# One layer: three sequence mixers, output projection, squared-ReLU MLP, final norm

A Trainium2 kernel in Tile, and a series of changes to it. Each change is traced through the code, then its result is given.

The kernel runs one layer over 512 positions of width 2048: it projects the input with `w_in`, runs stick-breaking, gated-linear and sliding-window mixers, projects with `w_out`, and applies an MLP with a squared ReLU. Float32 operands of the larger products are split into a rounded `F32R` part and a residual, and TensorE accumulates their products in one-bank PSUM tiles. Most of the large products use a seven-product Strassen schedule (`strassen`), whose partial sums VectorE and ScalarE fold into SBUF tiles. Mixer outputs pass through the DRAM tiles `dmix`, and the down-projection operands pass through `dS`. Every tile comes from a pool with a fixed slot count per tag, and the waits between engines and DMAs are generated from the tracked reads and writes of each tile.

## The inputs

The reference program's inputs, by name, type and shape:

~~~text
x: float32 [1, 512, 2048]
norm_mix: float32 [1, 2048]
w_in: float32 [1, 2048, 5136]
swa_sinks: float32 [1, 12]
rel_bias: float32 [32, 12]
gla_gate_w: float32 [1, 16, 384]
gla_gate_b: float32 [1, 384]
gla_norm: float32 [1, 192]
swa_out_norm: float32 [1, 768]
sb_out_norm: float32 [1, 512]
w_out: float32 [1, 2048, 2048]
norm_mlp: float32 [1, 2048]
w_mlp_in: float32 [1, 2048, 8192]
w_mlp_out: float32 [1, 8192, 2048]
norm_final: float32 [2048]
~~~

## The kernel

This version passes the check below. Parts that the changes do not touch are left out, as marked.

~~~python
import math
from contextlib import ExitStack, nullcontext
import numpy as np
import concourse.bass as bass
import concourse.tile as tile
from concourse import mybir
from concourse._compat import with_exitstack
F32 = mybir.dt.float32
F32R = mybir.dt.float32r
BF16 = mybir.dt.bfloat16
I32 = mybir.dt.int32
AF = mybir.ActivationFunctionType
ALU = mybir.AluOpType
AX = mybir.AxisListType
P = 128
SEQ = 512
NT = SEQ // P
DM = 2048
DFF = 8192
HD = 64
SWA_H = 12
SWA_KV = 4
GLA_H = 4
DK = 96
DV = 192
LR = 16
SB_H = 8
EPS = 1e-6
NEG = -1e30
O_AQ, O_AK, O_AV = 0, 768, 1024
O_BQ, O_BK, O_BV, O_BR, O_LR = 1280, 1664, 2048, 2816, 3584
O_CQ, O_CK, O_CV = 3600, 4112, 4624
# ... lines 33 to 54 left out
def trunk(ctx, tc, x, norm_mix, w_in, sinks, rel_bias, gate_w, gate_b, gla_norm,
          swa_norm, sb_norm, w_out, norm_mlp, w1, w2, norm_final, hconst, honehot, out):
    nc = tc.nc
    V, S, G, T = nc.vector, nc.scalar, nc.gpsimd, nc.tensor
    S.preload_act_table_set("natural_log_exp_and_others")
    cst = ctx.enter_context(tc.tile_pool(name="cst", bufs=1))
    wp = ctx.enter_context(tc.tile_pool(name="wp", bufs=2))
    tp4 = ctx.enter_context(tc.tile_pool(name="tp4", bufs=4))
    sm = ctx.enter_context(tc.tile_pool(name="sm", bufs=4))
    dp = ctx.enter_context(tc.tile_pool(name="dp", bufs=1, space=bass.MemoryType.DRAM))
    pg = ctx.enter_context(tc.tile_pool(name="pg", bufs=4, space=bass.MemoryType.PSUM))
    pz = ctx.enter_context(tc.tile_pool(name="pz", bufs=4, space=bass.MemoryType.PSUM))
    def bcast(src, n, parts=P):
        return src.rearrange("(o n) -> o n", o=1).broadcast_to([parts, n])
    ident = cst.tile([P, P], F32, name="ident")
    nc.sync.dma_start(ident, hconst[:, 0:P])
    mhalf = cst.tile([P, 4], F32, name="mhalf")
    V.memset(mhalf, -0.5)
    def rsqrt_mean(ss, n, width):
        v = sm.tile([P, n], F32, tag=f"v{n}", name="v")
        V.tensor_scalar(out=v, in0=ss, scalar1=1.0 / width, scalar2=EPS, op0=ALU.mult, op1=ALU.add)
        r = sm.tile([P, n], F32, tag=f"r{n}", name="r")
        G.tensor_tensor(out=r, in0=v, in1=mhalf[:, :n], op=ALU.pow)
        return r
    def split_psum(ps_ap, hi_ap, lo_ap):
        S.activation(hi_ap, ps_ap, AF.Copy)
        V.tensor_tensor(out=lo_ap, in0=ps_ap, in1=hi_ap.bitcast(F32), op=ALU.subtract)
    def weights(segs, first=True):
        parts = []
        with tc.high_priority() if first else nullcontext():
            raw = wp.tile([P, 4, 512], F32, tag="raw", name="raw", bufs=2)
# ... lines 86 to 90 left out
            for half in range(2):
                part = raw[:, 2 * half : 2 * half + 2]
                hi = wp.tile([P, 2, 512], F32R, tag="whi", name="whi", bufs=3)
                lo = wp.tile([P, 2, 512], F32R, tag="wlo", name="wlo", bufs=3)
# ... lines 95 to 97 left out
        return parts
    def products(ps, stat, mov, first, last):
        (sh, sl), (mh, ml) = stat, mov
        T.matmul(ps, lhsT=sh, rhs=mh, start=first, stop=False)
        T.matmul(ps, lhsT=sh, rhs=ml, start=False, stop=False)
        T.matmul(ps, lhsT=sl, rhs=mh, start=False, stop=last)
    def gemm_block(groups, acts, orient, evac, ahead=None):
        banks = []
        ng = len(groups)
        for gi, segs in enumerate(groups):
            wt = ahead(gi) if ahead else weights(segs)
            ah, al = acts[gi]
            for j in range(4):
                if gi == 0:
                    banks.append(pg.tile([P, 512], F32, tag="acc", name="acc"))
# ... lines 113 to 125 left out
    def bank(name):
        if nbank[0] < 0:
            if name != "Y":
                return pg.tile([P, 512], F32, tag="acc", name=name)
            nbank[0] = 4
        ring = [(pg, "acc")] * 4 + [(pz, "z")] * 4
        pool, tag = ring[nbank[0] % 8]
        nbank[0] += 1
        return pool.tile([P, 512], F32, tag=tag, name=name)
    def add(out_, a, b, eng=G):
        eng.tensor_tensor(out=out_, in0=a, in1=b, op=ALU.add)
    def sub(out_, a, b, eng=G):
        eng.tensor_tensor(out=out_, in0=a, in1=b, op=ALU.subtract)
    ORDER = ("A11", "S1", "S2", "A12", "S3", "S4", "A22")
    ORDER0 = ("A11", "A12", "S1", "S2", "S4", "S3", "A22")
    split = [None, None]
    def t_operands(quad, order, ahead=True, before=None):
        b11, b12, b21, b22 = ([quad(i, j, h) for h in range(2)] for i in (1, 2) for j in (1, 2))
        shape = [P, b11[0].shape[1], b11[0].shape[2]]
        def diff(o, a, b):
            for h in range(2):
                sub(o[h], a[h], b[h], V)
        src = {"A11": b11, "S1": b12, "S2": b12, "A12": b21, "S3": b11, "S4": b22, "A22": b21}
        for p in order:
            if before:
                before(p)
            with tc.high_priority() if ahead else nullcontext():
                res = []
                for half in src[p]:
                    hi = wp.tile(shape, F32R, tag="whi", name="whi", bufs=3)
                    lo = wp.tile(shape, F32R, tag="wlo", name="wlo", bufs=3)
                    split[:] = (S.activation(hi, half, AF.Copy).ins,
                                V.tensor_tensor(out=lo, in0=half, in1=hi.bitcast(F32), op=ALU.subtract).ins)
                    res.append((hi, lo))
                if p == "A11":
                    diff(b12, b12, b11)
                elif p == "S1":
                    diff(b12, b22, b12)
                elif p == "S2":
                    diff(b11, b12, b11)
                if p == max("S2", "A12", key=order.index):
                    diff(b21, b21, b12)
            yield p, res
    def raw_tiles(srcs, more):
        res = []
        with tc.high_priority():
            for i, ap in enumerate(srcs):
                raw = (wp, more)[i // 2].tile([P, 4, 512], F32, tag="raw", name="raw", bufs=2)
                nc.sync.dma_start(raw, ap.rearrange("(k p) n -> p k n", p=P))
                res.append(raw)
        return res
    def strassen(quad, sops, mm, nb, after, order=ORDER, before=None, by_rows=False, ahead=True, beside=None):
        X = Y = Z = None
        for p, wt in t_operands(quad, order, ahead, before):
            if beside:
                with tc.issue_after(split[0]), tc.issue_after(split[1]):
                    beside(order.index(p))
            if p == "A11":
                X = dst = [bank("X") for _ in range(nb)]
            elif p == "S1":
                Z = dst = [bank("Z") for _ in range(nb)]
            elif p == "A12":
                Y = dst = [bank("Y") for _ in range(nb)]
            else:
                dst = Z if p == "S4" else X
            starts = p in ("A11", "S1", "A12")
            for us in ((0,), (1,)) if by_rows and p == order[-1] else ((0, 1),):
                for h in range(2):
                    mm(dst, sops[p], wt[h], h, h == 0 and starts, us)
                after(p, X, Y, Z, us)
    ph1 = ExitStack()
    hp = ph1.enter_context(tc.tile_pool(name="hp", bufs=4, side="right"))
    pre = ExitStack()
    so = pre.enter_context(tc.tile_pool(name="so", bufs=1))
    px = ExitStack()
    xp = px.enter_context(tc.tile_pool(name="xp", bufs=1))
    def new_h(name):
        return (hp.tile([P, 4, 512], F32R, tag="hh", name=name + "h"),
                hp.tile([P, 4, 512], F32R, tag="hl", name=name + "l"))
    def t4k(name, shape):
        return tp4.tile(list(shape), F32, tag="t", name=name)
    def sa(name, shape=(P, 512), dt=F32):
        return ps.tile(list(shape), dt, tag="sa", name=name, bufs=6)
    def sb(name, shape=(P, 384), dt=F32):
        return p0.tile(list(shape), dt, tag="sb", name=name, bufs=6)
    def own(tag, bufs, name, shape=(P, 512), dt=F32):
        pool = ps if tag in ("raw2", "qkh", "v", "bias") else p0 if tag == "bqk" else pr if tag == "stage" else p1
        return pool.tile(list(shape), dt, tag=tag, name=name, bufs=bufs)
    def raw2(name):
        return own("raw2", 3, name)
    def qkh(name, shape=(P, 512), dt=F32):
        return own("qkh", 6, name, shape, dt)
    def stage(name):
        return own("stage", 3, name)
    def cv_stage(name):
        return so.tile([P, 512], F32, tag="cv", name=name, bufs=3)
    def values(name):
        return own("v", 2, name, (P, NT, HD))
    def junk():
        return tp4.tile([P, 512], BF16, tag="junk", name="junk", bufs=2)
    def kgroups(cols):
        return [[w_in[g * 512 : (g + 1) * 512, a:b] for a, b in cols] for g in range(4)]
    gT = cst.tile([P, 16], F32, name="gT")
    nc.sync.dma_start(gT, norm_mix)
    hT = [new_h(f"hT{q}") for q in range(4)]
    ssq = sm.tile([P, NT, 4], F32, tag="ssq", name="ssq")
    cv_groups = kgroups([(O_CV, O_CV + 512)])
    cv_weights = {}
    for q in range(4):
        xs = []
        for t in range(NT):
            xt = xp.tile([P, 512], F32, tag="xt", name="xt", bufs=16)
# ... lines 238 to 241 left out
        for a in range(4):
            tp = pz.tile([P, 512], F32, tag="z", name="tp")
# ... lines 244 to 251 left out
    ss4 = sm.tile([P, NT], F32, tag="ss4", name="ss4")
    V.reduce_sum(ss4, ssq, axis=AX.X)
    rt = cst.tile([P, NT], F32, name="rt")
    V.tensor_copy(rt, rsqrt_mean(ss4, NT, DM))
    R = cst.tile([P, SEQ], F32, name="R")
    ones = t4k("ones", (P, P))
    V.memset(ones, 1.0)
    def spread_rows():
        rp_ = pz.tile([P, 512], F32, tag="z", name="rps")
        for t in range(NT):
            diag = t4k("diag", (P, P))
            V.tensor_scalar_mul(diag, ident, rt[:, t : t + 1])
            T.matmul(rp_[:, t * P : (t + 1) * P], lhsT=ones, rhs=diag, start=True, stop=True)
        V.tensor_copy(R, rp_)
    dmix = {k: dp.tile([SEQ, w], F32, name=f"dmix{k}") for k, w in ((1536, 512), (0, 512), (512, 256), (768, 256), (1024, 512))}
    ev = [0]
    def scale_out(dst, src, scale):
        ev[0] += 1
        if ev[0] % 2 == 0:
            S.activation(dst, src, AF.Copy, scale=scale)
        else:
            V.tensor_scalar_mul(dst, src, scale)
    def copy_out(dst, src):
        ev[0] += 1
        if ev[0] % 2 == 0:
            S.copy(dst, src)
        else:
            V.tensor_copy(dst, src)
    def ev_rows(dst, stage=stage):
        def f(j, ps):
            tl = stage("rows")
            scale_out(tl, ps, rt[:, j : j + 1])
            nc.sync.dma_start(dst(j), tl)
        return f
    def ev_cols(dst):
        def f(j, ps):
            tl = stage("cols")
            V.tensor_tensor(out=tl, in0=ps, in1=R, op=ALU.mult)
            nc.sync.dma_start(dst[j], tl)
        return f
    def pipeline(items, stages, between=None):
        state = [dict() for _ in items]
        for step in range(len(items) + len(stages) - 1):
            if between and step in between:
                between[step]()
            for si in range(len(stages) - 1, -1, -1):
                k = step - si
                if 0 <= k < len(items):
                    with tc.high_priority() if si < 2 else nullcontext():
                        stages[si](state[k], *items[k])
    QS = HD ** -0.5
    dcv = dp.tile([SEQ, 512], F32, name="dcv")
    dcq, dck = ([dp.tile([P, SEQ], F32, name=f"{n}{j}") for j in range(4)] for n in ("dcq", "dck"))
    def cv_ahead(gi):
        return cv_weights[gi] if gi in cv_weights else weights(cv_groups[gi])
    def h_operands(g):
# ... lines 308 to 311 left out
        def whole(name):
            t = tp4.tile([P, 4, 256], F32, tag="t", name=name)
            hi, lo, _ = sops[name]
            add(t, hi.bitcast(F32), lo.bitcast(F32), V)
            return t
        def parts(name, t):
            hi, lo = (so.tile([P, 4, 256], F32R, tag="s", name=n, bufs=8) for n in ("sh", "sl"))
            S.activation(hi, t, AF.Copy)
            V.tensor_tensor(out=lo, in0=t, in1=hi.bitcast(F32), op=ALU.subtract)
            sops[name] = hi, lo, None
# ... lines 322 to 334 left out
    bdram = dp.tile([SWA_H, P, 384], F32, name="bdram")
    def t5_bias():
        rb = so.tile([33, SWA_H], F32, name="rb")
        nc.sync.dma_start(rb[0:32], rel_bias)
        V.memset(rb[32:33], 1.0)
        oh = so.tile([33, 384], F32, name="oh")
        nc.sync.dma_start(oh, honehot)
        bps = pz.tile([P, 512], F32, tag="z", name="bps")
        T.matmul(bps[:SWA_H, :384], lhsT=rb, rhs=oh, start=True, stop=True)
        bv_sb = so.tile([SWA_H, 384], F32, name="bv_sb")
# ... lines 345 to 349 left out
    so2 = pre.enter_context(tc.tile_pool(name="so2", bufs=1, reuse_waits="tile"))
    hops.append(h_operands(1))
    cqk = [so2.tile([P, 4, 512], F32, name=f"cqk{n}") for n in range(2)]
    for g in range(2):
        sops = hops[g]
        raws = raw_tiles([w_in[k : k + 512, c : c + 512] for k in (g * 1024, g * 1024 + 512) for c in (O_CQ, O_CK)], so2)
        def quad(i, j, h):
            return raws[2 * (i - 1) + j - 1][:, 2 * h : 2 * h + 2]
        def mm(dst, s, wt, h, start, rows):
            (sh, sl, _), (wh, wl) = s, wt
            for u in rows:
                for j in range(2):
                    js = slice((2 * u + j) * P, (2 * u + j + 1) * P)
                    o = dst[u][:, j * 256 : (j + 1) * 256]
                    for k in range(2):
# ... lines 365 to 367 left out
                        T.matmul(o, lhsT=wl[:, k, js], rhs=sh[:, kc], start=False, stop=h == 1 and k == 1, skip_group_check=True)
        def after(p, X, Y, Z, rows):
            bk, th, nh, first = {"A11": (X, 0, 0, 1), "S1": (Z, 1, 1, 1), "S2": (X, 0, 1, 1), "A12": (Y, 0, 0, 0),
                                 "S3": (X, 1, 1, 0), "S4": (Z, 0, 1, 0), "A22": (X, 1, 0, 1)}[p]
            for u in rows:
                a = cqk[nh][:, 2 * u : 2 * u + 2, th * 256 : (th + 1) * 256]
                b = bk[u].rearrange("p (j q) -> p j q", j=2)
                if g == 0 and first:
                    S.copy(a, b)
                else:
                    V.tensor_tensor(out=a, in0=b, in1=a, op=ALU.add)
            if g and p in ("S4", "A22"):
                for u in rows:
                    for j in (2 * u, 2 * u + 1):
                        a = cqk[nh][:, j]
                        (V if p == "A22" else G).tensor_tensor(out=a, in0=a, in1=R, op=ALU.mult)
                        nc.sync.dma_start((dcq, dck)[nh][j], a)
# ... lines 385 to 389 left out
    p0 = ph1.enter_context(tc.tile_pool(name="p0", bufs=1, reuse_waits="tile"))
    ps = ph1.enter_context(tc.tile_pool(name="ps", bufs=1, reuse_waits="tile"))
    pr = ph1.enter_context(tc.tile_pool(name="pr", bufs=1, reuse_waits="tile"))
    p1 = ph1.enter_context(tc.tile_pool(name="p1", bufs=1, reuse_waits="tile"))
    con = p1.tile([P, 2 * P + 2], F32, name="con")
# ... lines 395 to 400 left out
    identb = p0.tile([P, P], BF16, name="identb")
    negb = p0.tile([P, P], BF16, name="negb")
    V.tensor_copy(identb, ident)
    V.tensor_copy(negb, negf)
    sinkb = ps.tile([P, SWA_H], F32, name="sinkb")
    nc.sync.dma_start(sinkb, bcast(sinks, SWA_H))
    ggla = p1.tile([P, DV], F32, name="ggla")
    nc.sync.dma_start(ggla, bcast(gla_norm, DV))
    gw2 = p1.tile([33, 384], F32, name="gw2")
# ... lines 410 to 412 left out
    def twice(src):
        raw = raw2("raw2")
        for u in range(2):
            nc.sync.dma_start(raw[u * HD : (u + 1) * HD], src)
        return raw
    def split_q(raw):
        qh = qkh("qh", dt=F32R)
        S.activation(qh, raw, AF.Copy, scale=QS)
        hi = slice(HD, P)
        V.scalar_tensor_tensor(out=qh[hi], in0=raw[hi], scalar=QS, in1=qh[hi].bitcast(F32),
                               op0=ALU.mult, op1=ALU.subtract)
        return qh
    def split_k(raw):
        kh = qkh("kh", dt=F32R)
        kl = qkh("kl", dt=F32R)
        S.activation(kh, raw, AF.Copy)
        V.tensor_tensor(out=kl, in0=raw, in1=kh.bitcast(F32), op=ALU.subtract)
        return kh, kl
    def qk(z, qh, qs, k, ks, last=True):
        kh, kl = k
        T.matmul(z, lhsT=qh[:, qs], rhs=kh[:, ks], start=True, stop=False, skip_group_check=True)
        T.matmul(z, lhsT=qh[:, qs], rhs=kl[:, ks], start=False, stop=last, skip_group_check=True)
    hd, oC = {}, {}
    oc = [t4k("oc", (P, 2, 512)) for _ in range(2)]
    def sb_load(st, h, i):
        if i == 0:
            rows = slice(h % 2 * HD, h % 2 * HD + HD)
            v = values("cv")
            hd[h] = [twice(dcq[h // 2][rows]), twice(dck[h // 2][rows]), v]
            nc.sync.dma_start(v, dcv[:, h * HD : (h + 1) * HD].rearrange("(j p) d -> p j d", p=P))
    def sb_split(st, h, i):
        if i == 0:
            q, k, v = hd[h]
            hd[h] = split_q(q), split_k(k), v
    def sb_logits(st, h, i):
        n = (i + 1) * P
        m = max(n, 256)
        z = st["z"] = pz.tile([P, 512], F32, tag="z", name="z")
# ... lines 451 to 467 left out
    def sb_transpose(st, h, i):
        n = (i + 1) * P
        tp = pz.tile([P, 512], F32, tag="z", name="wtp")
        for j in range(i + 1):
            T.transpose(out=tp[:, j * P : (j + 1) * P], in_=st["c"][:, j * P : (j + 1) * P], identity=ident)
        wT = st["wT"] = sa("wT")
        copy_out(wT[:, :n], tp[:, :n])
    def sb_values(st, h, i):
        u = h % 2
        if i == 0 and u == 0:
            oC[h // 2] = pz.tile([P, 512], F32, tag="z", name="oC")
# ... lines 479 to 492 left out
    ss = sm.tile([P, NT], F32, tag="ss4", name="ss4")
# ... lines 494 to 500 left out
    dsil = [dp.tile([P, 768], F32, name=f"dsil{t}") for t in range(NT)]
    dav = dp.tile([SEQ, 256], F32, name="dav")
# ... lines 503 to 513 left out
    def ev_avr(j, ps):
        a = own("avst", 1, "av", (P, 256))
        S.activation(a, ps[:, :256], AF.Copy, scale=rt[:, j : j + 1])
        nc.sync.dma_start(dav[j * P : (j + 1) * P], a)
        silu_rows(j, ps[:, 256:], 0)
    gemm_block(kgroups([(O_AV, O_AV + 256), (O_BR, O_BR + 256)]), hT, "A", ev_avr)
    def ev_br(j, ps):
        for u in range(2):
            silu_rows(j, ps[:, u * 256 : (u + 1) * 256], 256 + u * 256)
# ... lines 523 to 528 left out
    lps = pz.tile([P, 512], F32, tag="z", name="lps")
# ... lines 530 to 533 left out
    blr = p0.tile([33, 512], F32, tag="blr", name="blr")
    V.memset(blr[32:33], 1.0)
    V.tensor_tensor(out=blr[0:32], in0=lps[0:32], in1=R[0:32], op=ALU.mult)
    dbc = [[dp.tile([P, 512], F32, name=f"dbc{i}{t}") for t in range(NT)] for i in range(3)]
    def b_block(i):
        gemm_block(kgroups([(O_BQ + i * 512, O_BQ + (i + 1) * 512)]), hT, "A", ev_rows(lambda j: dbc[i][j]))
# ... lines 540 to 552 left out
    def gl_load(st, t):
        st["bq"], st["bk"] = b_rows("bqk", "bq", t, 0), b_rows("bqk", "bk", t, 384)
    def gl_gates(st, t):
        ts = slice(t * P, (t + 1) * P)
        zp = pz.tile([P, 512], F32, tag="z", name="gate")
# ... lines 558 to 564 left out
        bp = pz.tile([P, 512], F32, tag="z", name="bcum")
# ... lines 566 to 571 left out
        lp = pz.tile([P, 512], F32, tag="z", name="blater")
# ... lines 573 to 576 left out
        dec = st["dec"] = sm.tile([P, 8], F32, tag="dec", name="dec")
        S.activation(dec[:DK], lp[:DK, 384:392], AF.Exp)
        G.tensor_tensor(out=ke, in0=st["bk"], in1=ke, op=ALU.mult)
    def gl_scores(st, t):
        if t:
            load_v(st, t)
        for nm in ("qd", "ki"):
            tp = pz.tile([P, 512], F32, tag="z", name="gtp")
# ... lines 585 to 588 left out
        sp = pz.tile([P, 512], F32, tag="z", name="sp")
# ... lines 590 to 595 left out
    def load_v(st, t):
        st["bv"] = b_rows("bv", "bva", t, 768), b_rows("bv", "bvb", t, 1152)
    def gl_values(st, t):
# ... lines 599 to 602 left out
        for c in range(2):
# ... lines 604 to 608 left out
            new = tp4.tile([DK, 768], F32, tag="t1", name="st", bufs=2)
            for pr, vt in enumerate(st["bv"]):
                dsp = pz.tile([P, 512], F32, tag="z", name="dsp")
# ... lines 612 to 615 left out
                for u in range(2):
# ... lines 617 to 621 left out
                    else:
                        V.scalar_tensor_tensor(out=new[:, hv], in0=state[:, hv], scalar=dec[:DK, 2 * h + c : 2 * h + c + 1],
                                               in1=dsp[:DK, us], op0=ALU.mult, op1=ALU.add)
            gst[0] = new
        ssb = sm.tile([P, GLA_H], F32, tag="ssb", name="ssb")
        ob = []
        os = [pz.tile([P, 512], F32, tag="z", name="oB") for _ in range(2)]
        for pr, vt in enumerate(st["bv"]):
            for u in range(2):
                h = 2 * pr + u
                us = slice(u * DV, (u + 1) * DV)
                T.matmul(os[pr][:, us], lhsT=sc[:, h * P : (h + 1) * P], rhs=vt[:, us], start=(u == 0), stop=False,
                         skip_group_check=True)
        for pr, o in enumerate(os):
            for u in range(2):
                h = 2 * pr + u
                us = slice(u * DV, (u + 1) * DV)
                hv = slice(h * DV, (h + 1) * DV)
                for c in range(2):
                    if prev[c] is not None:
                        cs = slice(c * 64, c * 64 + 64)
                        T.matmul(o[cs, us], lhsT=qdT[:DK, h * P + c * 64 : h * P + c * 64 + 64], rhs=prev[c][:, hv],
                                 start=False, stop=(u == 1 and c == 1), skip_group_check=True)
        for pr, o in enumerate(os):
            for u in range(2):
                h = 2 * pr + u
                S.activation(junk()[:, :DV], o[:, u * DV : (u + 1) * DV], AF.Square, accum_out=ssb[:, h : h + 1])
            obp = own("ob", 3, "ob", (P, 384))
            V.tensor_copy(obp, o[:, :384])
# ... lines 651 to 667 left out
    daqk = [[dp.tile([P, SEQ], F32, name=f"daqk{half}{j}") for j in range(4)] for half in range(2)]
    def aqk_block(half):
        gemm_block(kgroups([(O_AK + 128 * half, O_AK + 128 * half + 128), (O_AQ + 384 * half, O_AQ + 384 * half + 384)]),
                   hT, "W", ev_cols(daqk[half]))
# ... lines 672 to 694 left out
    def sw_logits(st, h, ip):
        if h % 2 == 0 and ip == 0:
            sw[h // 2] = [sm.tile([P, NT, 2], F32, tag=n, name=n, bufs=3) for n in ("mx", "nm", "den")]
        mx, nm, den = sw[h // 2]
        qh, bias = qb[h]
        z = pz.tile([P, 512], F32, tag="z", name="z")
        L = st["L"] = sa("L")
# ... lines 702 to 721 left out
    def sw_transpose(st, h, ip):
        tp = pz.tile([P, 512], F32, tag="z", name="ptp")
# ... lines 724 to 733 left out
    def sw_values(st, h, ip):
        hu, hq = h % 2, h // 2
        if hu == 0 and ip == 0:
            oA[hq] = pz.tile([P, 512], F32, tag="z", name="oA")
# ... lines 738 to 750 left out
        es = sm.tile([P, NT, 2], F32, tag="es", name="es")
# ... lines 752 to 756 left out
        for i in range(NT):
            V.tensor_tensor(out=oa[i][:, hq * P : (hq + 1) * P].rearrange("p (a d) -> p a d", a=2),
                            in0=o[:, i * P : (i + 1) * P].rearrange("p (a d) -> p a d", a=2),
                            in1=es[:, i].rearrange("p (a o) -> p a o", o=1).broadcast_to([P, 2, HD]), op=ALU.mult)
    pipeline([(h, ip) for h in range(SWA_H) for ip in range(2)],
             [sw_load, sw_split, sw_logits, sw_probs, sw_transpose, sw_values],
             {12: lambda: aqk_block(1)})
    gswa = [sa("gswa", (P, 384)) for _ in range(2)]
    for c in range(2):
        nc.sync.dma_start(gswa[c], bcast(swa_norm[c * 384 : (c + 1) * 384], 384))
    ss = sm.tile([P, NT, 2], F32, tag="ss8", name="ss8")
    for i in range(NT):
        for c in range(2):
            S.activation(junk()[:, :384], oa[i][:, c * 384 : (c + 1) * 384], AF.Square, accum_out=ss[:, i, c : c + 1])
    ssr = sm.tile([P, NT], F32, tag="ss4", name="ss4")
    V.reduce_sum(ssr, ss, axis=AX.X)
    r = rsqrt_mean(ssr, NT, 768)
    for i in range(NT):
        for c in range(2):
            o = oa[i][:, c * 384 : (c + 1) * 384]
            V.scalar_tensor_tensor(out=o, in0=o, scalar=r[:, i : i + 1], in1=gswa[c], op0=ALU.mult, op1=ALU.mult)
        nc.sync.dma_start(dmix[0][i * P : (i + 1) * P], oa[i][:, :512])
        nc.sync.dma_start(dmix[512][i * P : (i + 1) * P], oa[i][:, 512:])
    ph1.close()
    s1 = ctx.enter_context(tc.tile_pool(name="s1", bufs=16, side="right", reuse_waits="tile"))
    s3 = ctx.enter_context(tc.tile_pool(name="s3", bufs=4, side="right", reuse_waits="tile"))
    s4 = ctx.enter_context(tc.tile_pool(name="s4", bufs=1, side="right", reuse_waits="tile"))
    s2 = ctx.enter_context(tc.tile_pool(name="s2", bufs=9, side="right", reuse_waits="tile"))
    rp = ctx.enter_context(tc.tile_pool(name="rp", bufs=2, reuse_waits="tile"))
    def slot(pool, name, shape, dt=F32):
        return pool.tile(list(shape), dt, tag="s", name=name)
    nbank[0] = -1
    def row_group(acc, sops, wsrc, k1, k2, done=None, order=ORDER, rscale=None, before=None, beside=None):
        for np_ in range(2):
            raws = raw_tiles([wsrc[k : k + 512, n * 1024 + np_ * 512 : n * 1024 + np_ * 512 + 512]
                              for k in (k1, k2) for n in range(2)], rp)
            def quad(i, j, h):
                return raws[2 * (i - 1) + j - 1][:, 2 * h : 2 * h + 2]
            def mm(dst, s, wt, h, start, rows):
                (sh, sl, _), (wh, wl) = s, wt
                for u in rows:
                    us = slice(u * P, (u + 1) * P)
                    for k in range(2):
                        kc = 2 * h + k
                        T.matmul(dst[u], lhsT=sh[:, kc, us], rhs=wh[:, k], start=start and k == 0, stop=False, skip_group_check=True)
                        T.matmul(dst[u], lhsT=sh[:, kc, us], rhs=wl[:, k], start=False, stop=False, skip_group_check=True)
                        T.matmul(dst[u], lhsT=sl[:, kc, us], rhs=wh[:, k], start=False, stop=h == 1 and k == 1, skip_group_check=True)
            def after(p, X, Y, Z, rows):
                todo = {"A11": (X, 0, 0), "S1": (Z, 1, 1), "S2": (X, 0, 1), "A12": (Y, 0, 0),
                        "S3": (X, 1, 1), "S4": (Z, 0, 1), "A22": (X, 1, 0)}[p]
                bk, th, nh = todo
                for u in rows:
                    a = acc[2 * th + u][nh][:, np_ * 512 : np_ * 512 + 512]
                    if rscale:
                        V.scalar_tensor_tensor(out=a, in0=bk[u], scalar=rscale[2 * th + u], in1=a, op0=ALU.mult, op1=ALU.add)
                    else:
                        V.tensor_tensor(out=a, in0=bk[u], in1=a, op=ALU.add)
                if done:
                    done(p, np_, rows)
            strassen(quad, sops, mm, 2, after, order, None if np_ else before, by_rows=done and np_, beside=beside)
    places = [(s1, s1, True)] * 7 + [(s1, s2, True)] + [(s2, s2, True)] * 3
    def new_op():
        pool = places.pop(0)
        return slot(pool[0], "sh", (P, 4, 256), F32R), slot(pool[1], "sl", (P, 4, 256), F32R), pool
    def will_free(*names_ops):
        places.extend(op[2] for op in names_ops)
    def split_bank(ps, hi, lo):
        S.activation(hi, ps, AF.Copy)
        V.tensor_tensor(out=lo, in0=ps, in1=hi.bitcast(F32), op=ALU.subtract)
    def nat_transpose(nat, op, u):
        ps = bank("tp")
        for k in range(4):
            T.transpose(out=ps[:, k * P : (k + 1) * P], in_=nat[:, k * P : (k + 1) * P], identity=ident)
        us = slice(u * P, (u + 1) * P)
        split_bank(ps.rearrange("p (k q) -> p k q", q=P), op[0][:, :, us], op[1][:, :, us])
    def load_acc(src):
# ... lines 833 to 838 left out
        return rows
    def s_operands(a, put, spare, eng, order=ORDER):
        def each(f, o, x, y):
            for u, tiles in enumerate(zip(o, x, y)):
                f(*tiles, eng[u % len(eng)])
        t = []
        for p in order:
            if p == "S1":
                each(sub, a[1, 1], a[1, 1], a[2, 1])
                each(add, a[2, 1], a[2, 1], a[2, 2])
            elif p == "S2":
                t.extend(spare())
                each(sub, t, a[2, 2], a[1, 1])
            elif p == "S4":
                each(sub, a[1, 2], a[1, 2], t)
            put(p, {"A11": a[1, 1], "S1": a[2, 1], "S2": t, "A12": a[1, 2], "S3": a[1, 1],
                    "S4": a[1, 2], "A22": a[2, 2]}[p])
            yield p
    QUADS = ((1, 1), (2, 1), (2, 2), (1, 2))
    def mixed_operands(k1, k2, tile_=lambda n: tp4.tile([P, 2, 512], F32, tag="t", name=n), spare=None):
        a, sops = {}, {}
        for i, j in QUADS:
# ... lines 861 to 867 left out
            a[i, j] = [n]
        def put(name, tiles):
            op = sops[name] = new_op()
            for u in range(2):
                nat_transpose(tiles[0][:, u], op, u)
        steps = s_operands(a, put, lambda: [(spare or tile_)("spare")], (V,))
        def ready(p):
            assert next(steps) == p
            if p == ORDER[-1]:
                will_free(*(sops[p] for p in ORDER))
        return sops, ready
    with tc.high_priority():
        sops, ready = mixed_operands(1536, 1024, lambda n: slot(s3, n, (P, 2, 512)), lambda n: slot(s1, n, (P, 2, 512)))
    def first_ops(p):
        for q in {"A11": ORDER[:1], "S1": ORDER[1:]}.get(p, ()):
            ready(q)
# ... lines 884 to 888 left out
    dx2 = [[dp.tile([P, 1024], F32, name=f"dx2{t}{nh}") for nh in range(2)] for t in range(NT)]
    gm = cst.tile([P, 16], F32, name="gm")
    nc.sync.dma_start(gm, norm_mlp)
    up_ops = {}
    xsq = [sm.tile([P, 4], F32, tag="ssq4", name="xsq") for _ in range(NT)]
    AT = {"A11": (0, 0), "A12": (0, 1), "A21": (1, 0), "A22": (1, 1)}
# ... lines 895 to 907 left out
    def up_op(name, h, pools):
        op = slot(pools[0], "sh", (P, 4, 256), F32R), slot(pools[1], "sl", (P, 4, 256), F32R), pools
        up_ops.setdefault(name, []).append(op)
        return op
    def sum_op(name, h, src, *pools):
        hi, lo, _ = up_op(name, h, pools)
        S.activation(hi, src, AF.Copy)
        V.tensor_tensor(out=lo, in0=src, in1=hi.bitcast(F32), op=ALU.subtract)
    def temp(name, h, pool):
        if pool is None:
            part[name, h] = tp4.tile([P, 4, 256], F32, tag="t", name=name)
        else:
            part[name, h] = slot(pool, name, (P, 4, 256))
        return part[name, h]
    def plain_op(name, h, pool, *pools):
        f = temp(name, h, pool)
        for k, ps, g in chunks(name, h):
            S.activation(f[:, k], ps, AF.Copy, scale=g)
        sum_op(name, h, f, *pools)
# ... lines 927 to 934 left out
    def s2_op(h, *pools):
        t = part["A22", h]
        sub(t, t, part["A11", h], ENG[0][h])
        sum_op("S2", h, t, *pools)
    def s4_op(h, *pools):
        t = part["A12", h]
        sub(t, t, part["A22", h], ENG[1][h])
        sum_op("S4", h, t, *pools)
    def s3_op(h, *pools):
        t = part["S3", h]
        hi, lo, _ = up_op("S3", h, pools)
        S.activation(hi, t, AF.Copy, scale=-1.0)
        V.scalar_tensor_tensor(out=lo, in0=t, scalar=-1.0, in1=hi.bitcast(F32), op0=ALU.mult, op1=ALU.subtract)
    ENG = ((V, V), (V, V))
    STEPS = {
        (0, "A22"): lambda: (plain_op("A11", 0, None, s1, s1, True), plain_op("A12", 0, None, s1, s1, True)),
        (1, "A11"): lambda: plain_op("A22", 0, s2, s1, s2, True),
        (1, "A12"): lambda: plain_op("A11", 1, s2, s1, s1, True),
        (1, "S1"): lambda: a21(0, s4, s2, s2, True),
        (1, "S2"): lambda: None,
        (1, "S4"): lambda: plain_op("A12", 1, s2, s1, s1, True),
        (1, "S3"): lambda: plain_op("A22", 1, s2, s1, s1, True),
    }
    BEFORE = {
# ... lines 959 to 963 left out
    def row_rms2(sq, t):
        ss = sm.tile([P, 1], F32, tag="ss", name="ss")
        V.reduce_sum(ss, sq[t], axis=AX.X)
        v = cst.tile([P, 1], F32, name=f"r2{t}")
        V.tensor_scalar(out=v, in0=ss, scalar1=1.0 / DM, scalar2=EPS, op0=ALU.mult, op1=ALU.add)
        V.reciprocal(v, v)
        return v
    def row_scale(sq, t):
        ss = sm.tile([P, 1], F32, tag="ss", name="ss")
        V.reduce_sum(ss, sq[t], axis=AX.X)
        return rsqrt_mean(ss, 1, DM)
    FINAL = {"A12": (0, 0), "S3": (1, 1), "S4": (0, 1), "A22": (1, 0)}
    def squares(sq, t, nh, np_):
        junk = tp4.tile([P, 512], BF16, tag="junk", name="junk", bufs=2)
        S.activation(junk, acc[t][nh][:, np_ * 512 : np_ * 512 + 512], AF.Square,
                     accum_out=sq[t][:, 2 * np_ + nh : 2 * np_ + nh + 1])
    def x2_done(p, np_, rows):
        if (np_, p) in STEPS and rows[-1] == 1:
            STEPS[np_, p]()
# ... lines 983 to 986 left out
        for u in rows:
            t = 2 * th + u
            nc.sync.dma_start(dx2[t][nh][:, cs], acc[t][nh][:, cs])
            squares(xsq, t, nh, np_)
    row_group(acc, sops, w_out, 0, 512, x2_done, ORDER0)
    def up_operand(p):
        if p in BEFORE:
            BEFORE[p]()
    NG = DFF // 1024
    dS = [{p: [dp.tile([P, 4, 256], F32, name=f"dS{g}{p}{n}") for n in range(2)] for p in ORDER} for g in range(NG)]
    quads = {}
    def down_quads(b):
        g, j = divmod(b, 2)
        if j == 0:
            quads.clear()
        for i in (1, 2):
            if j == 0 or g == NG - 1:
                a = tp4.tile([P, 4, 256], F32, tag="t", name="av")
            else:
                a = slot((s1, s4)[i - 1], "av", (P, 4, 256))
            quads[i, j + 1] = a
    def down_split(g, p, t, last=False):
        hi = tp4.tile([P, 4, 256], F32R, tag="t1", name="dh", bufs=2)
        lo = t.bitcast(F32R) if last else tp4.tile([P, 4, 256], F32R, tag="t1", name="dl", bufs=2)
        S.activation(hi, t, AF.Copy)
        V.tensor_tensor(out=lo, in0=t, in1=hi.bitcast(F32), op=ALU.subtract)
        nc.sync.dma_start(dS[g][p][0], hi.bitcast(F32))
        nc.sync.dma_start(dS[g][p][1], lo.bitcast(F32))
    steps = {}
    def down_half(b, th):
        g, j = divmod(b, 2)
        q = dict(quads)
        def at(block, i, f):
            steps.setdefault((block, i), []).append(f)
        def s3():
            sub(q[1, 1], q[1, 1], q[2, 1], V)
            down_split(g, "S3", q[1, 1])
        def s12():
            add(q[2, 1], q[2, 1], q[2, 2], V)
            sub(q[1, 1], q[2, 2], q[1, 1], V)
        def s4():
            sub(q[1, 2], q[1, 2], q[1, 1], V)
            down_split(g, "S4", q[1, 2], True)
        if (j, th) == (0, 0):
            down_split(g, "A11", q[1, 1])
        elif (j, th) == (0, 1):
            at(b + 1, 4, s3)
        elif (j, th) == (1, 0):
            down_split(g, "A12", q[1, 2])
        else:
            at(b + 1, 3, lambda: down_split(g, "A22", q[2, 2]))
            at(b + 1, 4, s12)
            at(b + 1, 5, s4)
            then = b + 1 if g == NG - 2 else b + 2
            at(then, 5, lambda: down_split(g, "S1", q[2, 1], True))
            at(then, 6, lambda: down_split(g, "S2", q[1, 1]))
    def steps_of(block):
        def beside(i):
            for f in steps.pop((block, i), ()):
                f()
        return beside
    for b in range(DFF // 512):
        raws = raw_tiles([w1[k * 512 : (k + 1) * 512, b * 512 : (b + 1) * 512] for k in range(4)], rp)
        def wquad(i, j, h):
            return raws[2 * (i - 1) + h][:, :, (j - 1) * 256 : j * 256]
        def mm(dst, s, wt, h, start, rows):
            (sh, sl, _), (wh, wl) = s[h], wt
            for j in range(2):
                js = slice(j * P, (j + 1) * P)
                o = dst[0][:, j * 256 : (j + 1) * 256]
                for k in range(4):
                    T.matmul(o, lhsT=wh[:, k, js], rhs=sh[:, k], start=start and j == 0 and k == 0, stop=False, skip_group_check=True)
                    T.matmul(o, lhsT=wh[:, k, js], rhs=sl[:, k], start=False, stop=False, skip_group_check=True)
                    T.matmul(o, lhsT=wl[:, k, js], rhs=sh[:, k], start=False, stop=h == 1 and k == 3, skip_group_check=True)
        down_quads(b)
        done = []
        def view(th, nh):
            return quads[th + 1, b % 2 + 1][:, 2 * nh : 2 * nh + 2]
        def finish(th, nh):
            v = view(th, nh)
            S.activation(v, v, AF.Square)
            if th in done:
                down_half(b, th)
            done.append(th)
        def after(p, X, Y, Z, rows):
            bk = {"S1": Z, "S4": Z, "A12": Y}.get(p, X)[0].rearrange("p (j q) -> p j q", j=2)
            th, nh, first = {"A11": (0, 0, 1), "S1": (1, 1, 1), "S2": (0, 1, 1), "A12": (0, 0, 0),
                             "S3": (1, 1, 0), "S4": (0, 1, 0), "A22": (1, 0, 1)}[p]
            v = view(th, nh)
            if p == "A22":
                S.activation(v, bk, AF.Relu)
            elif first:
                S.copy(v, bk)
            else:
                V.tensor_tensor(out=v, in0=bk, in1=v, op=ALU.add)
                S.activation(v, v, AF.Relu)
            if not first or p == "A22":
                finish(th, nh)
        strassen(wquad, up_ops, mm, 1, after, *((ORDER0, up_operand) if b == 0 else ()), ahead=b > 0, beside=steps_of(b))
    fsq = [sm.tile([P, 4], F32, tag="ssq4", name="fsq") for _ in range(NT)]
    gfin = []
    def finish_rows(t):
        r = row_scale(fsq, t)
        for nh, np_ in ((0, 0), (1, 0), (1, 1), (0, 1)):
            cs = slice(np_ * 512, np_ * 512 + 512)
            a = acc[t][nh][:, cs]
            if t >= 2 and nh == 0 and np_:
                V.scalar_tensor_tensor(out=a, in0=a, scalar=r, in1=gfin[nh][:, cs], op0=ALU.mult, op1=ALU.mult)
            elif nh == 1 and np_ == 0:
                V.tensor_scalar_mul(a, a, r)
            else:
                S.activation(a, a, AF.Copy, scale=r)
            c0 = nh * 1024 + np_ * 512
            nc.sync.dma_start(out[t * P : (t + 1) * P, c0 : c0 + 512], a)
    def y_done(p, np_, rows):
        if p not in FINAL:
            return
# ... lines 1104 to 1113 left out
        if np_ and p == "S3":
            finish_rows(0)
            finish_rows(1)
    places = [op[2] for p in ORDER for op in up_ops[p] if op[2][2]]
    r2 = [row_rms2(xsq, t) for t in range(NT)]
    def down_operands(g):
        sops = {}
        for p in ORDER:
            op = sops[p] = new_op()
            for n in range(2):
                nc.sync.dma_start(op[n].bitcast(F32), dS[g][p][n])
        will_free(*(sops[p] for p in ORDER))
        return sops
    for g in range(NG):
        sops = down_operands(g)
        if g == 0:
            acc = load_acc(lambda t, nh: dx2[t][nh])
        if g == NG - 1:
            pool = places.pop(0)
            for nh in range(2):
                gt = slot(pool[nh], "gfin", (P, 1024))
                nc.sync.dma_start(gt, bcast(norm_final[nh * 1024 : (nh + 1) * 1024], 1024))
                gfin.append(gt)
        beside = steps_of(2 * NG + g)
        row_group(acc, sops, w2, g * 1024, g * 1024 + 512,
                  *((y_done, ORDER0) if g == NG - 1 else (None, ORDER)), rscale=r2, beside=beside)
_INS = ['x', 'norm_mix', 'w_in', 'swa_sinks', 'rel_bias', 'gla_gate_w', 'gla_gate_b', 'gla_norm',
        'swa_out_norm', 'sb_out_norm', 'w_out', 'norm_mlp', 'w_mlp_in', 'w_mlp_out', 'norm_final']
def kernel(**inputs):
    import concourse.bacc as _bacc
    from concourse.bass_utils import run_bass_kernel_spmd as _run
    nc = _bacc.Bacc("TRN2", target_bir_lowering=False, num_devices=1)
    arrays, args = {}, []
    def add(name, a):
        arrays[name] = a
        args.append(nc.dram_tensor(name, a.shape, mybir.dt.from_np(a.dtype), kind="ExternalInput").ap())
    for name in _INS:
        a = np.ascontiguousarray(inputs[name])
        if name not in ("rel_bias", "norm_final"):
            a = a[0]
        if name in ("norm_mix", "norm_mlp"):
            a = a.reshape(16, P).T
        add(f"in_{name}", np.ascontiguousarray(a))
    c, oh = host_constants()
    add("const_masks", c)
    add("const_buckets", oh)
    args.append(nc.dram_tensor("out", (SEQ, DM), F32, kind="ExternalOutput").ap())
    with tile.TileContext(nc, schedule_with_timeline_sim=True) as tc:
        trunk(tc, *args)
    r = _run(nc, [arrays], core_ids=[0])
    return np.asarray(r.results[0]["out"]).reshape(1, SEQ, DM)
~~~

## The check

Each version is built for the chip and then run in the instruction-level simulator with its race detector on. The run must end, and the outputs must be finite and agree with the reference within bounds. A version can fail by a data race (a PSUM bank conflict among them), a semaphore race, a deadlock, NaN or inf, wrong values, a read of memory that it has not written, or a refusal by the build. The simulator fills memory that was never written with NaN and refuses most reads of bytes that still belong to an earlier tile. Tile gives a tile its slot at its first write; tiles of one tag take their slots in the order in which the code first writes them, while other ready work may be reordered; a deadlock over slots is found when the kernel is built.

## Change 1, to the kernel above

~~~diff
--- before.py
+++ after.py
@@ -138,7 +138,6 @@
         eng.tensor_tensor(out=out_, in0=a, in1=b, op=ALU.subtract)
     ORDER = ("A11", "S1", "S2", "A12", "S3", "S4", "A22")
     ORDER0 = ("A11", "A12", "S1", "S2", "S4", "S3", "A22")
-    split = [None, None]
     def t_operands(quad, order, ahead=True, before=None):
         b11, b12, b21, b22 = ([quad(i, j, h) for h in range(2)] for i in (1, 2) for j in (1, 2))
         shape = [P, b11[0].shape[1], b11[0].shape[2]]
@@ -154,8 +153,8 @@
                 for half in src[p]:
                     hi = wp.tile(shape, F32R, tag="whi", name="whi", bufs=3)
                     lo = wp.tile(shape, F32R, tag="wlo", name="wlo", bufs=3)
-                    split[:] = (S.activation(hi, half, AF.Copy).ins,
-                                V.tensor_tensor(out=lo, in0=half, in1=hi.bitcast(F32), op=ALU.subtract).ins)
+                    S.activation(hi, half, AF.Copy)
+                    V.tensor_tensor(out=lo, in0=half, in1=hi.bitcast(F32), op=ALU.subtract)
                     res.append((hi, lo))
                 if p == "A11":
                     diff(b12, b12, b11)
@@ -174,12 +173,9 @@
                 nc.sync.dma_start(raw, ap.rearrange("(k p) n -> p k n", p=P))
                 res.append(raw)
         return res
-    def strassen(quad, sops, mm, nb, after, order=ORDER, before=None, by_rows=False, ahead=True, beside=None):
+    def strassen(quad, sops, mm, nb, after, order=ORDER, before=None, by_rows=False, ahead=True):
         X = Y = Z = None
         for p, wt in t_operands(quad, order, ahead, before):
-            if beside:
-                with tc.issue_after(split[0]), tc.issue_after(split[1]):
-                    beside(order.index(p))
             if p == "A11":
                 X = dst = [bank("X") for _ in range(nb)]
             elif p == "S1":
@@ -424,14 +420,14 @@
         return qh
     def split_k(raw):
         kh = qkh("kh", dt=F32R)
-        kl = qkh("kl", dt=F32R)
+        kl = qkh("kl", (HD, 512), F32R)
         S.activation(kh, raw, AF.Copy)
-        V.tensor_tensor(out=kl, in0=raw, in1=kh.bitcast(F32), op=ALU.subtract)
+        V.tensor_tensor(out=kl, in0=raw[:HD], in1=kh[:HD].bitcast(F32), op=ALU.subtract)
         return kh, kl
     def qk(z, qh, qs, k, ks, last=True):
         kh, kl = k
         T.matmul(z, lhsT=qh[:, qs], rhs=kh[:, ks], start=True, stop=False, skip_group_check=True)
-        T.matmul(z, lhsT=qh[:, qs], rhs=kl[:, ks], start=False, stop=last, skip_group_check=True)
+        T.matmul(z, lhsT=qh[:HD, qs], rhs=kl[:, ks], start=False, stop=last, skip_group_check=True)
     hd, oC = {}, {}
     oc = [t4k("oc", (P, 2, 512)) for _ in range(2)]
     def sb_load(st, h, i):
@@ -813,7 +809,7 @@
                         V.tensor_tensor(out=a, in0=bk[u], in1=a, op=ALU.add)
                 if done:
                     done(p, np_, rows)
-            strassen(quad, sops, mm, 2, after, order, None if np_ else before, by_rows=done and np_, beside=beside)
+            strassen(quad, sops, mm, 2, after, order, None if np_ else before, by_rows=done and np_)
     places = [(s1, s1, True)] * 7 + [(s1, s2, True)] + [(s2, s2, True)] * 3
     def new_op():
         pool = places.pop(0)
@@ -1012,39 +1008,24 @@
         V.tensor_tensor(out=lo, in0=t, in1=hi.bitcast(F32), op=ALU.subtract)
         nc.sync.dma_start(dS[g][p][0], hi.bitcast(F32))
         nc.sync.dma_start(dS[g][p][1], lo.bitcast(F32))
-    steps = {}
     def down_half(b, th):
         g, j = divmod(b, 2)
-        q = dict(quads)
-        def at(block, i, f):
-            steps.setdefault((block, i), []).append(f)
-        def s3():
-            sub(q[1, 1], q[1, 1], q[2, 1], V)
-            down_split(g, "S3", q[1, 1])
-        def s12():
-            add(q[2, 1], q[2, 1], q[2, 2], V)
-            sub(q[1, 1], q[2, 2], q[1, 1], V)
-        def s4():
-            sub(q[1, 2], q[1, 2], q[1, 1], V)
-            down_split(g, "S4", q[1, 2], True)
+        a = quads
         if (j, th) == (0, 0):
-            down_split(g, "A11", q[1, 1])
+            down_split(g, "A11", a[1, 1])
         elif (j, th) == (0, 1):
-            at(b + 1, 4, s3)
+            sub(a[1, 1], a[1, 1], a[2, 1], V)
+            down_split(g, "S3", a[1, 1])
         elif (j, th) == (1, 0):
-            down_split(g, "A12", q[1, 2])
+            down_split(g, "A12", a[1, 2])
         else:
-            at(b + 1, 3, lambda: down_split(g, "A22", q[2, 2]))
-            at(b + 1, 4, s12)
-            at(b + 1, 5, s4)
-            then = b + 1 if g == NG - 2 else b + 2
-            at(then, 5, lambda: down_split(g, "S1", q[2, 1], True))
-            at(then, 6, lambda: down_split(g, "S2", q[1, 1]))
-    def steps_of(block):
-        def beside(i):
-            for f in steps.pop((block, i), ()):
-                f()
-        return beside
+            down_split(g, "A22", a[2, 2])
+            add(a[2, 1], a[2, 1], a[2, 2], V)
+            down_split(g, "S1", a[2, 1], True)
+            sub(a[1, 1], a[2, 2], a[1, 1], V)
+            down_split(g, "S2", a[1, 1])
+            sub(a[1, 2], a[1, 2], a[1, 1], V)
+            down_split(g, "S4", a[1, 2], True)
     for b in range(DFF // 512):
         raws = raw_tiles([w1[k * 512 : (k + 1) * 512, b * 512 : (b + 1) * 512] for k in range(4)], rp)
         def wquad(i, j, h):
@@ -1082,7 +1063,7 @@
                 S.activation(v, v, AF.Relu)
             if not first or p == "A22":
                 finish(th, nh)
-        strassen(wquad, up_ops, mm, 1, after, *((ORDER0, up_operand) if b == 0 else ()), ahead=b > 0, beside=steps_of(b))
+        strassen(wquad, up_ops, mm, 1, after, *((ORDER0, up_operand) if b == 0 else ()), ahead=b > 0)
     fsq = [sm.tile([P, 4], F32, tag="ssq4", name="fsq") for _ in range(NT)]
     gfin = []
     def finish_rows(t):
@@ -1134,9 +1115,7 @@
                 gt = slot(pool[nh], "gfin", (P, 1024))
                 nc.sync.dma_start(gt, bcast(norm_final[nh * 1024 : (nh + 1) * 1024], 1024))
                 gfin.append(gt)
-        beside = steps_of(2 * NG + g)
-        row_group(acc, sops, w2, g * 1024, g * 1024 + 512,
-                  *((y_done, ORDER0) if g == NG - 1 else (None, ORDER)), rscale=r2, beside=beside)
+        row_group(acc, sops, w2, g * 1024, g * 1024 + 512, *((y_done, ORDER0) if g == NG - 1 else (None, ORDER)), rscale=r2)
 _INS = ['x', 'norm_mix', 'w_in', 'swa_sinks', 'rel_bias', 'gla_gate_w', 'gla_gate_b', 'gla_norm',
         'swa_out_norm', 'sb_out_norm', 'w_out', 'norm_mlp', 'w_mlp_in', 'w_mlp_out', 'norm_final']
 def kernel(**inputs):
~~~

The change runs the work `down_half` had queued in `steps` at once, removing the `beside` and `issue_after` plumbing, and gives `kl` only the first `HD` partitions. Two things are to be checked: whether each in-place `sub`, `add` and `down_split` on `quads` follows the last reader of the value it overwrites, and whether `qk` still sums every product the logits need over its partitions.

`finish` calls `down_half(b, th)` once both `nh` halves of `th` are squared. In both orders S4 completes `th` 0 before A22 completes `th` 1. At `(0, 0)` A11 is split from `a[1, 1]`; at `(0, 1)` the `sub` turns that tile into S3, after both reads of A11. A12 is split at `(1, 0)`. At `(1, 1)` `a[2, 2]` is split and never overwritten. `add` makes `a[2, 1]` S1, after the S3 difference read it. `sub(a[1, 1], a[2, 2], a[1, 1], V)` follows the S3 split and gives A22 - A11 + A21, which is S2. `a[1, 2]` less S2 is S4. The two in-place splits, S1 and S4, end their tiles' use. Every overwrite follows its last reader, and tracked dependencies supply the waits.

`twice` puts two copies of `src` on the 128 partitions of `raw`. `split_q` leaves rounded q on partitions 0 to 63 and its residual on 64 to 127. The first matmul of `qk` sums both against `kh`; the second, over 64 partitions, adds rounded q against `kl`. Only residual times residual is missing, the term that `products` also omits, so the logits stay accurate.

Verdict: it passes the check.

Result: the version passed the check.

## Change 2, to the kernel above

~~~diff
--- before.py
+++ after.py
@@ -637,12 +637,13 @@
                 h = 2 * pr + u
                 us = slice(u * DV, (u + 1) * DV)
                 hv = slice(h * DV, (h + 1) * DV)
+                T.matmul(o[:, us], lhsT=sc[:, h * P : (h + 1) * P], rhs=vt[:, us], start=(u == 0), stop=False,
+                         skip_group_check=True)
                 for c in range(2):
                     if prev[c] is not None:
                         cs = slice(c * 64, c * 64 + 64)
                         T.matmul(o[cs, us], lhsT=qdT[:DK, h * P + c * 64 : h * P + c * 64 + 64], rhs=prev[c][:, hv],
                                  start=False, stop=(u == 1 and c == 1), skip_group_check=True)
-        for pr, o in enumerate(os):
             for u in range(2):
                 h = 2 * pr + u
                 S.activation(junk()[:, :DV], o[:, u * DV : (u + 1) * DV], AF.Square, accum_out=ssb[:, h : h + 1])
~~~

The change adds the `sc` by `vt` matmul to the loop over `os` in `gl_values` and joins that loop with the one that squares and copies out each `o`. Two things are to be checked: whether `vt` in the added matmul is the values tile of the pair `pr` that `o` accumulates, and whether each product counts exactly once in `o` given the `start` flags.

`load_v` puts two tiles in `st["bv"]`: `bva`, from column 768, for heads 0 and 1, and `bvb`, from column 1152, for heads 2 and 3. `vt` is bound by `for pr, vt in enumerate(st["bv"])`, which ends before the joined loop. `for pr, o in enumerate(os)` binds only `pr` and `o`, so `vt` is `bvb` in both passes. With `pr` 0 the added matmul pairs `sc` of heads 0 and 1 with the values of heads 2 and 3.

The earlier loop had left the right product in `os[0]`. The added matmul at `u` 0 has `start=True`; the Trainium skill's page "PSUM — Partial Sum Buffer" states that this clears the written bits of the whole bank over the quadrants written. Columns 0 to 191 are overwritten, and at `u` 1 columns 192 to 383, now clear, are overwritten too. Each product therefore counts once, and `pr` 1 is right. For `pr` 0 the right product is lost, the `prev[c]` terms land on the wrong one, and `obp` carries wrong values for two heads in every `t`.

Verdict: it gives wrong values.

Result: the version gave wrong values.

~~~text
output 0 (1, 512, 2048): relative error 6.089e-01 (under 2e-2 is asked for); farthest at (0, 499, 1072): -1.432718276977539 for 1.944095492362976
~~~

## Change 3, on top of change 1

~~~diff
--- before.py
+++ after.py
@@ -621,24 +621,19 @@
             gst[0] = new
         ssb = sm.tile([P, GLA_H], F32, tag="ssb", name="ssb")
         ob = []
-        os = [pz.tile([P, 512], F32, tag="z", name="oB") for _ in range(2)]
         for pr, vt in enumerate(st["bv"]):
-            for u in range(2):
-                h = 2 * pr + u
-                us = slice(u * DV, (u + 1) * DV)
-                T.matmul(os[pr][:, us], lhsT=sc[:, h * P : (h + 1) * P], rhs=vt[:, us], start=(u == 0), stop=False,
-                         skip_group_check=True)
-        for pr, o in enumerate(os):
+            o = pz.tile([P, 512], F32, tag="z", name="oB")
             for u in range(2):
                 h = 2 * pr + u
                 us = slice(u * DV, (u + 1) * DV)
                 hv = slice(h * DV, (h + 1) * DV)
+                T.matmul(o[:, us], lhsT=sc[:, h * P : (h + 1) * P], rhs=vt[:, us], start=(u == 0), stop=False,
+                         skip_group_check=True)
                 for c in range(2):
                     if prev[c] is not None:
                         cs = slice(c * 64, c * 64 + 64)
                         T.matmul(o[cs, us], lhsT=qdT[:DK, h * P + c * 64 : h * P + c * 64 + 64], rhs=prev[c][:, hv],
                                  start=False, stop=(u == 1 and c == 1), skip_group_check=True)
-        for pr, o in enumerate(os):
             for u in range(2):
                 h = 2 * pr + u
                 S.activation(junk()[:, :DV], o[:, u * DV : (u + 1) * DV], AF.Square, accum_out=ssb[:, h : h + 1])
@@ -782,7 +777,7 @@
     def slot(pool, name, shape, dt=F32):
         return pool.tile(list(shape), dt, tag="s", name=name)
     nbank[0] = -1
-    def row_group(acc, sops, wsrc, k1, k2, done=None, order=ORDER, rscale=None, before=None, beside=None):
+    def row_group(acc, sops, wsrc, k1, k2, done=None, order=ORDER, rscale=None, before=None):
         for np_ in range(2):
             raws = raw_tiles([wsrc[k : k + 512, n * 1024 + np_ * 512 : n * 1024 + np_ * 512 + 512]
                               for k in (k1, k2) for n in range(2)], rp)
@@ -941,7 +936,7 @@
         hi, lo, _ = up_op("S3", h, pools)
         S.activation(hi, t, AF.Copy, scale=-1.0)
         V.scalar_tensor_tensor(out=lo, in0=t, scalar=-1.0, in1=hi.bitcast(F32), op0=ALU.mult, op1=ALU.subtract)
-    ENG = ((V, V), (V, V))
+    ENG = ((G, G), (G, G))
     STEPS = {
         (0, "A22"): lambda: (plain_op("A11", 0, None, s1, s1, True), plain_op("A12", 0, None, s1, s1, True)),
         (1, "A11"): lambda: plain_op("A22", 0, s2, s1, s2, True),
~~~

The change handles one `oB` tile per head pair in a single loop of `gl_values`, drops the `beside` parameter of `row_group`, and sets `ENG` to the GpSimd engine. Two things are to be checked: whether `o`, `vt` and the `start` flags agree for both heads of a pair, and whether the operands that `s2_op` and `s4_op` pass through `ENG` are all in SBUF.

`for pr, vt in enumerate(st["bv"])` binds the pair and its values together, and `o` is taken from `pz` in the same pass, so heads `2 * pr` and `2 * pr + 1` read their own tile. `o` is 512 fp32, one bank. At `u` 0 `start=True` clears the bank's written bits and fills columns 0 to 191 on 128 partitions; the `prev[c]` matmuls add there, where bits are set. At `u` 1 columns 192 to 383 are still clear, so the first matmul overwrites and its `prev[c]` matmuls add. No second start falls between, and the squares and `obp` copy follow both heads.

`s2_op` and `s4_op` pass `part` tiles for A11, A12 and A22. `plain_op` makes them through `temp`, from `tp4` or, in `STEPS`, `s2`; neither pool has a PSUM space. The Trainium skill's page "PSUM — Partial Sum Buffer" bars GpSimd from PSUM, and in `plain_op` the PSUM chunks are read by `S.activation` alone. The dropped `beside` was no longer used in `row_group`, so nothing else changes.

Verdict: it passes the check.

Result: the version passed the check.

## Change 4, on top of change 3

~~~diff
--- before.py
+++ after.py
@@ -420,14 +420,14 @@
         return qh
     def split_k(raw):
         kh = qkh("kh", dt=F32R)
-        kl = qkh("kl", (HD, 512), F32R)
+        kl = qkh("kl", dt=F32R)
         S.activation(kh, raw, AF.Copy)
-        V.tensor_tensor(out=kl, in0=raw[:HD], in1=kh[:HD].bitcast(F32), op=ALU.subtract)
+        V.tensor_tensor(out=kl, in0=raw, in1=kh.bitcast(F32), op=ALU.subtract)
         return kh, kl
     def qk(z, qh, qs, k, ks, last=True):
         kh, kl = k
         T.matmul(z, lhsT=qh[:, qs], rhs=kh[:, ks], start=True, stop=False, skip_group_check=True)
-        T.matmul(z, lhsT=qh[:HD, qs], rhs=kl[:, ks], start=False, stop=last, skip_group_check=True)
+        T.matmul(z, lhsT=qh[:, qs], rhs=kl[:, ks], start=False, stop=last, skip_group_check=True)
     hd, oC = {}, {}
     oc = [t4k("oc", (P, 2, 512)) for _ in range(2)]
     def sb_load(st, h, i):
@@ -861,7 +861,7 @@
             op = sops[name] = new_op()
             for u in range(2):
                 nat_transpose(tiles[0][:, u], op, u)
-        steps = s_operands(a, put, lambda: [(spare or tile_)("spare")], (V,))
+        steps = s_operands(a, put, lambda: [(spare or tile_)("spare")], (G if k1 else V,))
         def ready(p):
             assert next(steps) == p
             if p == ORDER[-1]:
~~~

The change makes `kl` span all 128 partitions again in `split_k` and `qk`, and lets `mixed_operands` run its sums and differences on GpSimd when `k1` is nonzero. Two things are to be checked: whether both halves of `kl` are written and contribute correct terms to `z`, and whether `s_operands` gives GpSimd only SBUF tiles, overwritten after `nat_transpose` has read them.

`twice` writes `raw` on partitions 0 to 63 and again on 64 to 127, and `split_k` writes `kh` and now `kl` over all 128. `split_q` leaves rounded q in the first half of `qh` and its residual in the second. In `qk` the first matmul sums rounded q and residual against `kh`, the second sums both against `kl`. Together they give all four products, that is the full q times the full k, and no partition of `kl` is unwritten.

`(G if k1 else V,)` is a one-element tuple, so `eng[u % len(eng)]` is GpSimd when `k1` is 1536. The `tile_` and `spare` arguments give tiles of `tp4`, `s3` and `s1`, all SBUF pools; PSUM is touched by `T.transpose` and by `split_bank` on ScalarE and VectorE. `a[1, 1]` is overwritten at S1, after `put` of A11 has transposed it, and `a[1, 2]` at S4, after `put` of A12. `a[2, 1]` is summed after the difference read it. The tracked dependencies make GpSimd wait for TensorE's reads.

Verdict: it passes the check.

Result: the version passed the check.

## Change 5, to the kernel above

~~~diff
--- before.py
+++ after.py
@@ -138,7 +138,6 @@
         eng.tensor_tensor(out=out_, in0=a, in1=b, op=ALU.subtract)
     ORDER = ("A11", "S1", "S2", "A12", "S3", "S4", "A22")
     ORDER0 = ("A11", "A12", "S1", "S2", "S4", "S3", "A22")
-    split = [None, None]
     def t_operands(quad, order, ahead=True, before=None):
         b11, b12, b21, b22 = ([quad(i, j, h) for h in range(2)] for i in (1, 2) for j in (1, 2))
         shape = [P, b11[0].shape[1], b11[0].shape[2]]
@@ -154,8 +153,8 @@
                 for half in src[p]:
                     hi = wp.tile(shape, F32R, tag="whi", name="whi", bufs=3)
                     lo = wp.tile(shape, F32R, tag="wlo", name="wlo", bufs=3)
-                    split[:] = (S.activation(hi, half, AF.Copy).ins,
-                                V.tensor_tensor(out=lo, in0=half, in1=hi.bitcast(F32), op=ALU.subtract).ins)
+                    S.activation(hi, half, AF.Copy)
+                    V.tensor_tensor(out=lo, in0=half, in1=hi.bitcast(F32), op=ALU.subtract)
                     res.append((hi, lo))
                 if p == "A11":
                     diff(b12, b12, b11)
@@ -174,12 +173,9 @@
                 nc.sync.dma_start(raw, ap.rearrange("(k p) n -> p k n", p=P))
                 res.append(raw)
         return res
-    def strassen(quad, sops, mm, nb, after, order=ORDER, before=None, by_rows=False, ahead=True, beside=None):
+    def strassen(quad, sops, mm, nb, after, order=ORDER, before=None, by_rows=False, ahead=True):
         X = Y = Z = None
         for p, wt in t_operands(quad, order, ahead, before):
-            if beside:
-                with tc.issue_after(split[0]), tc.issue_after(split[1]):
-                    beside(order.index(p))
             if p == "A11":
                 X = dst = [bank("X") for _ in range(nb)]
             elif p == "S1":
@@ -424,14 +420,14 @@
         return qh
     def split_k(raw):
         kh = qkh("kh", dt=F32R)
-        kl = qkh("kl", dt=F32R)
+        kl = qkh("kl", (HD, 512), F32R)
         S.activation(kh, raw, AF.Copy)
-        V.tensor_tensor(out=kl, in0=raw, in1=kh.bitcast(F32), op=ALU.subtract)
+        V.tensor_tensor(out=kl, in0=raw[:HD], in1=kh[:HD].bitcast(F32), op=ALU.subtract)
         return kh, kl
     def qk(z, qh, qs, k, ks, last=True):
         kh, kl = k
         T.matmul(z, lhsT=qh[:, qs], rhs=kh[:, ks], start=True, stop=False, skip_group_check=True)
-        T.matmul(z, lhsT=qh[:, qs], rhs=kl[:, ks], start=False, stop=last, skip_group_check=True)
+        T.matmul(z, lhsT=qh[:HD, qs], rhs=kl[:, ks], start=False, stop=last, skip_group_check=True)
     hd, oC = {}, {}
     oc = [t4k("oc", (P, 2, 512)) for _ in range(2)]
     def sb_load(st, h, i):
@@ -786,7 +782,7 @@
     def slot(pool, name, shape, dt=F32):
         return pool.tile(list(shape), dt, tag="s", name=name)
     nbank[0] = -1
-    def row_group(acc, sops, wsrc, k1, k2, done=None, order=ORDER, rscale=None, before=None, beside=None):
+    def row_group(acc, sops, wsrc, k1, k2, done=None, order=ORDER, rscale=None, before=None):
         for np_ in range(2):
             raws = raw_tiles([wsrc[k : k + 512, n * 1024 + np_ * 512 : n * 1024 + np_ * 512 + 512]
                               for k in (k1, k2) for n in range(2)], rp)
@@ -813,7 +809,7 @@
                         V.tensor_tensor(out=a, in0=bk[u], in1=a, op=ALU.add)
                 if done:
                     done(p, np_, rows)
-            strassen(quad, sops, mm, 2, after, order, None if np_ else before, by_rows=done and np_, beside=beside)
+            strassen(quad, sops, mm, 2, after, order, None if np_ else before, by_rows=done and np_)
     places = [(s1, s1, True)] * 7 + [(s1, s2, True)] + [(s2, s2, True)] * 3
     def new_op():
         pool = places.pop(0)
@@ -1082,7 +1078,7 @@
                 S.activation(v, v, AF.Relu)
             if not first or p == "A22":
                 finish(th, nh)
-        strassen(wquad, up_ops, mm, 1, after, *((ORDER0, up_operand) if b == 0 else ()), ahead=b > 0, beside=steps_of(b))
+        strassen(wquad, up_ops, mm, 1, after, *((ORDER0, up_operand) if b == 0 else ()), ahead=b > 0)
     fsq = [sm.tile([P, 4], F32, tag="ssq4", name="fsq") for _ in range(NT)]
     gfin = []
     def finish_rows(t):
@@ -1134,9 +1130,7 @@
                 gt = slot(pool[nh], "gfin", (P, 1024))
                 nc.sync.dma_start(gt, bcast(norm_final[nh * 1024 : (nh + 1) * 1024], 1024))
                 gfin.append(gt)
-        beside = steps_of(2 * NG + g)
-        row_group(acc, sops, w2, g * 1024, g * 1024 + 512,
-                  *((y_done, ORDER0) if g == NG - 1 else (None, ORDER)), rscale=r2, beside=beside)
+        row_group(acc, sops, w2, g * 1024, g * 1024 + 512, *((y_done, ORDER0) if g == NG - 1 else (None, ORDER)), rscale=r2)
 _INS = ['x', 'norm_mix', 'w_in', 'swa_sinks', 'rel_bias', 'gla_gate_w', 'gla_gate_b', 'gla_norm',
         'swa_out_norm', 'sb_out_norm', 'w_out', 'norm_mlp', 'w_mlp_in', 'w_mlp_out', 'norm_final']
 def kernel(**inputs):
~~~

The change removes the `beside` parameter and its calls from `strassen` and `row_group`, leaves `down_half` and `steps` as they are, and gives `kl` only the first `HD` partitions. Two things are to be checked: whether every `dS` tile that `down_operands` loads has been written by a `down_split`, and whether `qk` still sums every product the logits need with the shorter `kl`.

`down_half` splits at once in two cases only: A11 at `(0, 0)` and A12 at `(1, 0)`. S3, A22, S1, S2 and S4 are handed to `at`, which appends a function to `steps` under a block and a step index. Such a function runs when a `beside` from `steps_of` pops it, and the diff removes both printed calls, `beside=steps_of(b)` and `beside = steps_of(2 * NG + g)`. For each `g`, then, 4 of the 14 tiles in `dS[g]` are stored, and the five queued operands stay in the dictionary.

`qk` is not at fault. `qh` holds rounded q on partitions 0 to 63 and its residual on 64 to 127; both meet `kh`, and `qh[:HD]` meets `kl`. Only residual times residual is absent, as in `products`.

`down_operands(0)` walks `ORDER`. Both A11 tiles were stored. Next comes S1, and `nc.sync.dma_start(op[n].bitcast(F32), dS[g][p][n])` with `n` 0 reads a DRAM tile that nothing wrote, which is NaN in the simulator. A chip would multiply stale bytes into `acc`.

Verdict: it produces NaN or inf.

Result: the version produced NaN or inf.

~~~text
NonfiniteError: dS0S10_7068 has 131072 nan elements, 100%
~~~
